# A change to a kernel

A Trainium2 kernel in raw Bass. Each change is traced through the code before it is run; then its result is given, and at the end why.

## The inputs

From the reference program:

~~~python
D_MODEL = 1024
BATCH = 1
SEQ = 256
DEPTH = 2
GRID_W = 64
CTX_LEN = 256
N_MOD = 9
D_FF = 2816
RMS_EPS = 1e-6
NEG_INF = -1e30
ROPE_THETA = 10000.0
N_MIX_GROUPS = 4
GROUP_W = D_MODEL // N_MIX_GROUPS
MIX_W = N_MIX_GROUPS * GROUP_W
MLA_HEADS = 4
MLA_NOPE = 64
MLA_ROPE = 32
MLA_V = GROUP_W // MLA_HEADS
MLA_Q_LORA = 256
MLA_KV_LORA = 128
MLA_QBLK = 128
NAT_HEADS = 4
NAT_HD = GROUP_W // NAT_HEADS
NAT_KR = 8
NAT_KC = 16
GDN_HEADS = 4
GDN_DK = 64
GDN_DV = GROUP_W // GDN_HEADS
GDN_CHUNK = 64
SSM_HEADS = 4
SSM_P = GROUP_W // SSM_HEADS
SSM_GROUPS = 2
SSM_STATE = 128
SSM_CHUNK = 128
CONV_K = 5
MLA_COLS = MLA_Q_LORA + MLA_KV_LORA + MLA_ROPE
NAT_COLS = 3 * GROUP_W
GDN_QK = GDN_HEADS * GDN_DK
GDN_QKV = 2 * GDN_QK + GDN_HEADS * GDN_DV
GDN_COLS = GDN_QKV + GROUP_W + 4 * GDN_HEADS
SSM_XBC = GROUP_W + 2 * SSM_GROUPS * SSM_STATE
SSM_COLS = GROUP_W + SSM_XBC + 2 * SSM_HEADS
IN_COLS = MLA_COLS + NAT_COLS + GDN_COLS + SSM_COLS
~~~

The reference program's inputs, by name, type and shape:

~~~text
x: float32 [1, 256, 1024]
c: float32 [1, 1024]
ctx: float32 [1, 256, 1024]
c_ctx: float32 [1024]
w_mod: float32 [2, 1024, 9216]
b_mod: float32 [2, 9216]
norm_g: float32 [2, 6, 1024]
ffn1_w1: float32 [2, 1024, 2816]
ffn1_w3: float32 [2, 1024, 2816]
ffn1_w2: float32 [2, 2816, 1024]
ffn2_w1: float32 [2, 1024, 2816]
ffn2_w3: float32 [2, 1024, 2816]
ffn2_w2: float32 [2, 2816, 1024]
w_in: float32 [2, 1024, 3256]
w_out: float32 [2, 1024, 1024]
mla_gq: float32 [2, 256]
mla_gkv: float32 [2, 128]
mla_wuq: float32 [2, 256, 384]
mla_wukv: float32 [2, 128, 512]
mla_gout: float32 [2, 256]
nat_rpb: float32 [2, 4, 15, 31]
nat_gout: float32 [2, 256]
gdn_conv_w: float32 [2, 5, 768]
gdn_a_log: float32 [2, 2, 4]
gdn_dt_bias: float32 [2, 2, 4]
gdn_gnorm: float32 [2, 64]
ssm_conv_w: float32 [2, 5, 768]
ssm_conv_b: float32 [2, 768]
ssm_a_log: float32 [2, 2, 4]
ssm_dt_bias: float32 [2, 2, 4]
ssm_d: float32 [2, 4]
ssm_gnorm: float32 [2, 256]
~~~

## The kernel

This version passes the check below. Parts that the changes do not touch are left out, as marked.

~~~python
from contextlib import ExitStack
import numpy as np
import concourse.bass as bass
from concourse import mybir
F32 = mybir.dt.float32
F32R = mybir.dt.float32r
ALU = mybir.AluOpType
ACT = mybir.ActivationFunctionType
AX = mybir.AxisListType.X
P = 128
RING = 4
SLOT = 8 * 272
# ... lines 13 to 15 left out
C_IDENT, C_ONES, C_TRI, C_NEG, C_HALF, C_NATM = 0, 128, 256, 512, 768, 896
C_COS, C_SIN, C_ROT, C_PAIR, C_LEV = 960, 1216, 1472, 1504, 1632
# ... lines 18 to 24 stand in the diff
    c[:, C_IDENT:C_IDENT + P] = j == i
    c[:, C_ONES:C_ONES + P] = 1.0
# ... lines 27 to 32 stand in the diff
    c[:, C_FLIP:C_FLIP + P] = (j // grid_w == i // grid_w) & (j % grid_w == grid_w - 1 - i % grid_w)
    q, k = grid_w - 1 - np.arange(P)[:, None] % grid_w, np.arange(grid_w)[None, :]
    first = np.clip(q - window // 2, 0, grid_w - window)
    c[:, C_NATM:C_NATM + grid_w] = np.where((k >= first) & (k < first + window), 0.0, NEG)
# ... lines 37 to 60 left out
def trunk(nc, out, consts, x, c, ctx, c_ctx, w_mod, b_mod, norm_g, ffn1_w1, ffn1_w3, ffn1_w2,
# ... lines 62 to 64 left out
    LAYERS, D, _ = w_in.shape
    KC = D // P
    FF = ffn1_w1.shape[2]
    FB = FF // P
    LAT, CTX = x.shape[1], ctx.shape[1]
    T = LAT + CTX
    HALF = CTX
    assert LAT == CTX == 256 and D == 1024 and FF == 2816
    NMOD = w_mod.shape[2] // D
# ... lines 74 to 76 left out
    MLA_SCALE, NAT_SCALE, GDN_SCALE = 96 ** -0.5, 64 ** -0.5, 64 ** -0.5
    PARTS = 2
    HB = FB // PARTS
    MOD_PIECES = NMOD * D // 256
    IN_PIECES = [[(1184, 256)], [(1440, 256)], [(1696, 256)], [(1952, 272)], [(2224, 256), (3248, 8)],
                 [(2480, 256)], [(2736, 256)], [(2992, 256)], [(0, 256)], [(256, 160)], [(416, 256)],
                 [(672, 256)], [(928, 256)]]
# ... lines 84 to 93 stand in the diff
                   (("out", l), OUT_PIECES, True)]
        stages += [((name, l, 1), count, True) for name, count in FFN_PIECES]
    PIECES, SPLIT, SPLIT_PIECE = {}, [], []
    def next_piece(name, is_split):
        PIECES.setdefault(name, []).append(len(SPLIT))
        SPLIT.append(len(SPLIT_PIECE) if is_split else None)
        if is_split:
            SPLIT_PIECE.append(len(SPLIT) - 1)
    for name, count, is_split in stages:
        for j in range(count):
# ... lines 104 to 109 stand in the diff
        MOD_PIECE += PIECES[place]
    FIRST_PIECES = [PIECES[name][0] for name in PIECES if name[0] in ("up0", "in")]
    def ffn_mod(l, f, part, j):
        place = MOD_AFTER.get((f"up{part}", l, f))
        if place is None or not 1 <= j <= MOD_PLAN[place]:
            return None
        return MOD_FIRST[place] + j - 1
    es = ExitStack()
    with es:
# ... lines 119 to 124 left out
        cst = sb("cst", [P, C_END])
# ... lines 126 to 129 left out
        modT = sb("modT", [P, LAYERS, NMOD * KC, 2])
        gpre = sb("gpre", [P, 3, KC, 2])
# ... lines 132 to 134 left out
        epsc = sb("epsc", [P, 2])
        std = sb("std", [P, 64])
        rst = sb("rst", [P, 64])
# ... lines 138 to 140 left out
        ps = [es.enter_context(nc.psum_tensor(f"bank{b}", [P, 512], F32)) for b in range(8)]
        sems = {}
        def sem(name):
            if name not in sems:
                sems[name] = es.enter_context(nc.semaphore(name))
            return sems[name]
        ident = cst[:, C_IDENT:C_IDENT + P]
        ones = cst[:, C_ONES:C_ONES + P]
# ... lines 149 to 153 left out
        def view(at, *shape, parts=slice(0, P)):
            n = int(np.prod(shape))
            v = arena[parts, at:at + n]
            if len(shape) == 1:
                return v
            names = "abcd"[:len(shape)]
            return v.rearrange(f"p ({' '.join(names)}) -> p {' '.join(names)}",
                               **{k: s for k, s in zip(names, shape)})
# ... lines 162 to 167 left out
        wh_in, wl_in = rounded("wh_in", 19584, 2, SLOT), rounded("wl_in", 23936, 2, SLOT)
        sq = view(16384, KC, T)
# ... lines 170 to 175 stand in the diff
        zgS = view(7232, NT, 264)
        cT = view(8288, 3, T)
# ... lines 178 to 231 left out
        weights_landed = [sem(f"weights_landed{s}") for s in range(RING)]
# ... lines 233 to 240 left out
        def linked(eng, s):
            count = [0]
            def link(ins):
                count[0] += 1
                ins.then_inc(s, 1)
                eng.wait_ge(s, count[0])
            return link
        pieces_done = sem("pieces_done")
        wh_ready, wl_ready = sem("wh_ready"), sem("wl_ready")
        uh_ready, ul_ready = sem("uh_ready"), sem("ul_ready")
        ul_pool, x_added = sem("ul_pool"), sem("x_added")
        post_ready, y_gained = sem("post_ready"), sem("y_gained")
        inverse_ready, inverse_spread = sem("inverse_ready"), sem("inverse_spread")
        hh_ready, hl_ready = sem("hh_ready"), sem("hl_ready")
        row_copied, row_turned, mod_copied = sem("row_copied"), sem("row_turned"), sem("mod_copied")
# ... lines 256 to 260 left out
        x_ready, x_squared, x_scaled = sem("x_ready"), sem("x_squared"), sem("x_scaled")
        u_dve, u_act = sem("u_dve"), sem("u_act")
        sums_ready, rms_ready = sem("sums_ready"), sem("rms_ready")
# ... lines 264 to 286 left out
        def att_units(l):
            tiles = range(NT) if l < LAYERS - 1 else (2, 3)
# ... lines 289 to 295 left out
        def first_out(l):
            return 0 if l < LAYERS - 1 else CTX
# ... lines 298 to 301 left out
        def state_only(l, n):
            return n * P < first_out(l)
# ... lines 304 to 310 stand in the diff
            return (2 * PARTS + 1) * KC * l + (0, PARTS * KC, (PARTS + 1) * KC)[j]
        def halves(l, after):
            return (0, 1) if l < LAYERS - 1 or not after else (1,)
        def pre_halves(l, j):
            return halves(l, j == 2)
        def post_halves(l, j):
            return halves(l, j >= 1)
        def after(l, j):
            return (l, j + 1) if j < 2 else (l + 1, 0)
        def tiles_of(hs):
            return [2 * h + i for h in hs for i in range(2)]
        def wait_x(eng, q, m):
            if m in POOL_ADDS:
                eng.wait_ge(x_added, len(POOL_ADDS) * q + POOL_ADDS.index(m) + 1)
            else:
# ... lines 326 to 336 stand in the diff
            bounds = [MOD_FIRST["mix", l]]
            for count in counts:
                bounds.append(bounds[-1] + count)
            assert bounds[-1] == bounds[0] + MOD_PLAN["mix", l]
            pieces = list(zip(bounds, bounds[1:]))
# ... lines 342 to 345 left out
        def _(sp):
            def piece(n, srcs):
                if n >= RING:
                    before = SPLIT[n - RING]
                    if before is None:
                        sp.wait_ge(pieces_done, n - RING + 1)
                    else:
                        sp.wait_ge(wl_ready, before + 1)
                for dst, src in srcs:
                    sp.dma_start(dst, src).then_inc(weights_landed[n % RING], 16)
            def cols(n, k, w):
                return ring[:, n % RING, 0:k * w].rearrange("p (k w) -> p k w", k=k)
            def mod_piece(g):
                l, p = divmod(g, MOD_PIECES)
                n = MOD_PIECE[g]
                src = rows(w_mod[l])[:, :, p * 256:(p + 1) * 256]
                piece(n, [(cols(n, KC, 256)[:, h:h + 4, :], src[:, h:h + 4, :]) for h in (0, 4)])
            def mod_pieces(place, first=0, last=None):
                if place not in MOD_PLAN:
                    return
                for g in range(MOD_FIRST[place] + first, MOD_FIRST[place] + (last or MOD_PLAN[place])):
                    mod_piece(g)
# ... lines 368 to 379 left out
            def ffn(l, f, w1, w3, w2):
                for part in range(PARTS):
# ... lines 382 to 387 stand in the diff
                        piece(n, down(j, n))
            sp.dma_start(cst[:, 0:C_LEV], consts[:, 0:C_LEV]).then_inc(head_in, 16)
            sp.dma_start(cst[:, C_FLIP:C_END], consts[:, C_FLIP:C_END]).then_inc(head_in, 16)
            sp.dma_start(crow[0:8, :], c_ctx.rearrange("(k p) -> k p", p=P)).then_inc(head_in, 16)
            sp.dma_start(crow[8:16, :], c[0].rearrange("(k p) -> k p", p=P)).then_inc(head_in, 16)
            mod_pieces(("start", 0), last=RING)
            for t in range(NT):
                src = (ctx if t < 2 else x)[0, (t % 2) * P:(t % 2 + 1) * P, :]
                sp.dma_start(xin[:, t, :], src).then_inc(params_in, 16)
            dmas = NT
            for l in range(LAYERS):
# ... lines 399 to 416 left out
                for dst, src in rows_of:
                    sp.dma_start(dst, src).then_inc(params_in, 16)
                dmas += len(rows_of)
            sp.dma_start(cst[:, C_LEV:C_FLIP], consts[:, C_LEV:C_FLIP]).then_inc(params_in, 16)
# ... lines 421 to 423 left out
            for l in range(LAYERS):
                ffn(l, 0, ffn1_w1, ffn1_w3, ffn1_w2)
                wi, wo = rows(w_in[l]), rows(w_out[l])
                for j, ranges in enumerate(IN_PIECES):
                    n = PIECES["in", l][j]
# ... lines 429 to 432 left out
                                     (dst[:, :, w:w + w1], wi[:, :, c1:c1 + w1])])
# ... lines 434 to 439 stand in the diff
                             ).then_inc(mla_w_in, 16)
                sp.dma_start(mlaw[:, 768:1280], mla_wukv[l]).then_inc(mla_w_in, 16)
                with nc.allow_non_contiguous_dma(reason="Toeplitz expansion of the window bias"):
                    for t in range(2):
                        for rq in range(2):
                            for h in range(NH):
# ... lines 446 to 448 left out
                                sp.dma_start(dst, src).then_inc(nat_bias_in, 16)
                mod_pieces(("mix", l), first=RING)
# ... lines 451 to 455 left out
            sp.wait_ge(sem("out_copied"), 4)
            sp.dma_start(out.rearrange("b (t p) n -> p (b t) n", p=P), view(0, 2, D)).then_inc(sem("stored"), 16)
            sp.wait_ge(sem("stored"), 16)
        @block.tensor
        def _(pe):
            meet = meeting(pe)
            def landed(n):
                pe.wait_ge(weights_landed[n % RING], 32 * (n // RING + 1))
            def setup():
                pe.wait_ge(params_in, 16 * PARAM_DMAS)
                pe.wait_ge(mod_copied, START_EARLY)
# ... lines 467 to 478 left out
            def mod_turn(g, bank):
                pe.wait_ge(row_copied, g + 1)
                for b in range(2):
                    turned = pe.matmul(bank[:, 256 + 2 * b:258 + 2 * b], mod_row[:, b * P:(b + 1) * P],
                                       cst[:, C_SEL:C_SEL + 2], start=True, stop=True)
                turned.then_inc(row_turned, 1)
            def mod_product(g, bank, bank_free):
                n = MOD_PIECE[g]
                landed(n)
                if bank_free:
                    pe.wait_ge(mod_copied, bank_free)
                for k in range(KC):
                    at = slice(32 * (k % 4), 32 * (k % 4) + 32)
                    product = pe.matmul(bank[at, 256:512], scT[:, 2 * k:2 * k + 32], ring[:, n % RING, k * 256:(k + 1) * 256],
                                        start=k < 4, stop=k >= 4)
                product.then_inc(pieces_done, 1)
            def mod_work(first, last, banks=(6,)):
                def bank(g):
                    return ps[banks[(g - first) % len(banks)]]
                for g in range(first, last):
                    mod_product(g, bank(g), g if g == first else max(g - len(banks) + 1, first))
                    if g > first and len(banks) == 2:
# ... lines 501 to 538 stand in the diff
                pe.matmul(bank, w_hi, x_lo, start=False, stop=False)
                return pe.matmul(bank, w_lo, x_hi, start=False, stop=last)
            def ffn(l, f, hs):
# ... lines 542 to 544 left out
                for part in range(PARTS):
                    g0 = FB * i + HB * part
                    for j, n in enumerate(PIECES[f"up{part}", l, f]):
                        b = SPLIT[n] % 2
                        pe.wait_ge(wl_ready, SPLIT[n] + 1)
# ... lines 550 to 553 left out
                        for g, k in order:
# ... lines 555 to 559 left out
                            if k == KC - 1:
                                last.then_inc((w1_done, pieces_done)[g], 1)
# ... lines 562 to 565 left out
                    for j, n in enumerate(PIECES[f"down{part}", l, f]):
                        b = SPLIT[n] % 2
                        pe.wait_ge(wl_ready, SPLIT[n] + 1)
# ... lines 569 to 575 left out
                        last.then_inc(pieces_done, 1)
            def proj(l):
                def product(n, k):
# ... lines 579 to 591 left out
                pe.wait_ge(wl_ready, SPLIT[PIECES["in", l][0]] + 1)
# ... lines 593 to 598 left out
                pe.drain().then_inc(pieces_done, 1)
                for n in range(2, NU):
                    j = UNITS[n][1]
                    if j != UNITS[n - 1][1]:
                        pe.wait_ge(wl_ready, SPLIT[PIECES["in", l][j]] + 1)
# ... lines 604 to 608 left out
                    if n == IN_LAST_UNIT[j]:
                        pe.drain().then_inc(pieces_done, 1)
                mod_work(*mix_pieces(l)["in"])
            def mla_prep(l):
# ... lines 613 to 616 left out
                pe.matmul(ps[7][:, :], ones, csq[:, 2, :], start=True, stop=True).then_inc(sem("c_sums"), 1)
                mods = mix_pieces(l)["mla"]
# ... lines 619 to 627 left out
                pe.wait_ge(mod_copied, mods[0][1])
# ... lines 629 to 646 left out
            def attention(l):
# ... lines 648 to 653 left out
                def scores(u):
# ... lines 655 to 666 left out
                    if biased:
                        last = pe.matmul(bank[:, CTX:T], flip, natb[:, t - 2, h, :], start=False, stop=True,
                                         skip_group_check=True)
                    last.then_inc(sem("att_scores"), 1)
                def turn(u):
                    _, t, _ = units[u]
# ... lines 673 to 731 left out
            def decays(bank, t, d, kind):
                last = pe.matmul(bank[:, :].rearrange("p (h n) -> p h n", h=NH), ident,
                                 negmask(d).unsqueeze(1).to_broadcast([P, NH, P]), start=True, stop=False,
                                 skip_group_check=True)
# ... lines 736 to 741 left out
            def invert(l):
                mods = mix_pieces(l)["invert"]
# ... lines 744 to 759 left out
                pe.wait_ge(mod_copied, mods[NT - 1][1])
# ... lines 761 to 788 left out
            def scan(l):
                for n in range(NT):
# ... lines 791 to 813 left out
                    mods = mix_pieces(l)["scan"][n]
# ... lines 815 to 841 left out
                    pe.wait_ge(mod_copied, mods[1])
# ... lines 843 to 863 left out
            def out_proj(l, hs):
                t0 = HALF * hs[0]
                for m in range(KC):
# ... lines 867 to 879 left out
                    if b == 1:
                        pe.drain().then_inc(pieces_done, 1)
# ... lines 882 to 891 left out
            pe.transpose(ps[1][:, 0:16], crow[0:16, :], ident[0:16, 0:16]).then_inc(cond_turned, 1)
# ... lines 893 to 898 left out
            pe.wait_ge(mod_copied, MOD_PLAN["start", 0])
# ... lines 900 to 920 left out
        def _(act):
# ... lines 922 to 924 left out
            def setup():
# ... lines 926 to 932 left out
                    A(xT[:, m, :], ps[(2 + m) % 8][:, :], ACT.Copy).then_inc(setup_copied, 1)
                for l in range(LAYERS):
                    link(A(gpar[:, l, 16:32], gpar[:, l, 16:32], ACT.Exp))
            def mod_row_out(g, bank):
                act.wait_ge(pieces_done, MOD_PIECE[g] + 1)
                if g:
                    act.wait_ge(row_turned, g)
                A(mod_row[:, :], bank[:, 256:512], ACT.Copy).then_inc(row_copied, 1)
            def mod_column_out(g, bank):
                l, p = divmod(g, MOD_PIECES)
                act.wait_ge(row_turned, g + 1)
                A(modT[:, l, 2 * p:2 * p + 2, :], bank[:, 256:260].rearrange("p (b v) -> p b v", b=2),
                  ACT.Copy).then_inc(mod_copied, 1)
            def mod_work(first, last, banks=(6,)):
                def bank(g):
                    return ps[banks[(g - first) % len(banks)]]
                for g in range(first, last):
                    if g > first and len(banks) == 2:
                        mod_column_out(g - 1, bank(g - 1))
                    mod_row_out(g, bank(g))
                    if g == last - 1 or len(banks) == 1:
                        mod_column_out(g, bank(g))
            def round_piece(n, floats, high=wh):
                act.wait_ge(weights_landed[n % RING], 32 * (n // RING + 1))
                if SPLIT[n] >= 2:
                    act.wait_ge(pieces_done, SPLIT_PIECE[SPLIT[n] - 2] + 1)
# ... lines 959 to 968 stand in the diff
                    act.wait_ge(post_ready, q + 1)
                act.wait_ge(y_sq, KC * q + m + 1)
                for h in hs:
                    y = uT[:, m, h * HALF:(h + 1) * HALF]
                    last = A(y, y, ACT.Copy, scale=gpost[:, j, m, h:h + 1])
                last.then_inc(y_gained, 1)
            def load_sqrt():
                A(small[:, 60:61], epsc[:, 0:1], ACT.Sqrt)
            def round_next(l, j):
                l2, j2 = after(l, j)
                if l2 == LAYERS:
                    return
                if j2 == 1:
                    act.wait_ge(pieces_done, PIECES["down1", l, 0][-1] + 1)
# ... lines 983 to 998 stand in the diff
                        act.wait_ge(x_scaled, 8 * p + m + 1)
                        A(u[:, m, 0:CTX], u[:, m, 0:CTX], ACT.Identity, scale=gpre[:, j, m, 0:1],
                          bias=modT[:, l, 3 * j * KC + m, 0:1]).then_inc(u_act, 1)
                    act.wait_ge(u_dve, 8 * p + m + 1)
                    if 0 in hs:
# ... lines 1004 to 1012 stand in the diff
                for part in range(PARTS):
                    up, down = PIECES[f"up{part}", l, f], PIECES[f"down{part}", l, f]
                    g0 = FB * i + HB * part
                    for j in range(HB):
                        if j < HB - 1:
                            round_piece(up[j + 1], 2048)
                        else:
                            round_piece(down[0], HB * P)
# ... lines 1021 to 1025 left out
                        if j and ffn_mod(l, f, part, j - 1) is not None:
                            mod_column_out(ffn_mod(l, f, part, j - 1), ps[6])
                        if ffn_mod(l, f, part, j) is not None:
                            mod_row_out(ffn_mod(l, f, part, j), ps[6])
                    if part == PARTS - 1:
                        load_sqrt()
                    for j in range(KC):
                        if j < KC - 1:
                            round_piece(down[j + 1], HB * P)
                        elif part + 1 < PARTS:
# ... lines 1036 to 1044 stand in the diff
                        to, b = unit[4]
                        if unit[1] == j and to == "cin":
                            act.wait_ge(conv_done, 12 * l + b + 1)
                            bias = prm[:, l, 180 + b - 6:181 + b - 6] if b >= 6 else 0.0
                            c = convT[:, b, first_of(l, unit[4]):T]
                            A(c, c, ACT.Silu, bias=bias)
# ... lines 1051 to 1054 left out
                for n, (kind, j, c0, w, (to, b)) in enumerate(UNITS):
# ... lines 1056 to 1059 left out
                    scale = 1.0
# ... lines 1061 to 1067 left out
                    elif to in ("cT", "nqkT"):
                        t0 = first_of(l, (to, b))
                        dst, src = {"cT": cT, "nqkT": nqkT}[to][:, b, t0:T], bank[:, t0:T]
                        scale = NAT_SCALE if to == "nqkT" and b < 2 else 1.0
# ... lines 1072 to 1075 left out
                    A(dst, src, ACT.Copy, scale=scale).then_inc(proj_copied, 1)
# ... lines 1077 to 1079 left out
            def mla_prep(l):
# ... lines 1081 to 1088 left out
                mods = mix_pieces(l)["mla"]
# ... lines 1090 to 1119 left out
            def scan_prep(l):
# ... lines 1121 to 1127 left out
                for b in range(4):
# ... lines 1129 to 1131 left out
                    A(qksq[:, b, a:T], ps[b][:, a:T], ACT.Sqrt, bias=epsc[:, 1:2] if b < 2 else epsc[:, 0:1],
                      scale=grow).then_inc(sem("qk_std"), 1)
                act.wait_ge(sem("gate_abs"), l + 1)
                A(gates[:, 2], gates[:, 1], ACT.Exp, scale=-1.0)
                A(gates[:, 7, :, 0:8], zgG[:, :, 256:264], ACT.Exp, scale=-1.0).then_inc(sem("gate_exp"), 1)
# ... lines 1137 to 1148 left out
            def exps(bank, dst, t, d, kind, s):
                for h in range(NH):
                    c0 = d * 8 + kind * 4 + h
                    last = A(dst[:, d, h * P:(h + 1) * P], bank[:, h * P:(h + 1) * P], ACT.Exp,
                             bias=gates[:, 1, t, c0:c0 + 1])
                last.then_inc(s, 1)
            def invert(l):
# ... lines 1156 to 1170 left out
                def spread(dst, src, t):
                    for q in range(4):
                        o = slice(32 * q, 32 * q + 32)
                        at = src[o, :, :].rearrange("p x (d t h) -> p d t h x", d=2, t=NT)
                        last = A(dst.rearrange("p d (h n) -> p d h n", h=NH)[o, :, :, o], at[:, :, t], ACT.Copy)
                    return last
                def place(t):
                    spread(UT[:, :, t, :], lane_c, t)
                    act.wait_ge(sem("tm_zero"), NT * l + t + 1)
                    spread(Tms[t % 2], lane_a, t).then_inc(sem("tu_set"), 1)
# ... lines 1181 to 1192 left out
            def scan(l):
                for n in range(NT):
# ... lines 1195 to 1200 left out
                    mods = mix_pieces(l)["scan"][n]
# ... lines 1202 to 1208 left out
                for b in range(4):
                    act.wait_ge(sem("scan_feature_major"), 4 * l + b + 1)
                    at = (195, 195, 193, 194)[b]
                    A(uT[:, 4 + b, t0:T], ps[b][:, t0:T], ACT.Copy, scale=prm[:, l, at:at + 1])
            def out_proj(l, hs):
                t0 = HALF * hs[0]
                for j in range(OUT_PIECES):
                    round_piece(PIECES["out", l][j], 2048)
                    if j == 0:
                        for m in range(KC):
                            A(uh[:, m, t0:T], uT[:, m, t0:T], ACT.Copy).then_inc(uh_ready, 1)
                    for m in range(2 * j - 4, 2 * j - 2):
# ... lines 1221 to 1227 stand in the diff
                    act.wait_ge(sem("out_turned"), i + 1)
                    A(view(i * 512, 512), ps[i][:, :], ACT.Copy).then_inc(sem("out_copied"), 1)
# ... lines 1230 to 1259 left out
        def _(dve):
            meet = meeting(dve)
            link = linked(dve, sem("dve_link"))
            V = nc.vector
            TT, STT, TS = V.tensor_tensor, V.scalar_tensor_tensor, V.tensor_scalar
# ... lines 1265 to 1268 left out
            def setup():
                V.memset(epsc[:, 0:1], EPS)
                V.memset(epsc[:, 1:2], EPS * GDN_SCALE ** -2).then_inc(sem("const_set"), 1)
                for n in range(GATE_CREDIT):
                    V.memset(small[:, 52 + n:53 + n], 0.0).then_inc(gated, 1)
                    V.memset(small[:, 54 + n:55 + n], 0.0).then_inc(hl_ready, 1)
                for n in range(Y_CREDIT):
                    V.memset(small[:, 56 + n:57 + n], 0.0).then_inc(y_copied, 1)
            def split_rest(n, floats, parts=(wh, wl)):
                dve.wait_ge(wh_ready, SPLIT[n] + 1)
                if n - 1 in FIRST_PIECES:
                    dve.wait_ge(wl_ready, SPLIT[n])
                at = ring[:, n % RING, 0:floats]
                high, low = parts
                b = SPLIT[n] % 2
                TT(low[:, b, 0:floats], at, high[:, b, 0:floats].bitcast(F32), ALU.subtract
                   ).then_inc(wl_ready, 1)
            def neg_a():
                for l in range(LAYERS):
                    link(TS(gpar[:, l, 16:32], gpar[:, l, 16:32], -1.0, None, ALU.mult))
            def part(l, i):
                return modT[:, l, i * KC:(i + 1) * KC, :]
            def pre_gains(l, j):
                dve.wait_ge(mod_copied, MOD_PIECES * l + 12 * j + 8)
                both = modT[:, l, 3 * j * KC:(3 * j + 2) * KC, :]
                link(TT(both, both, wide(prm[:, l, 3 * j * KC:(3 * j + 2) * KC], 2), ALU.add))
                g = wide(prm[:, l, 72 + 2 * j * KC:72 + (2 * j + 1) * KC], 2)
                link(STT(gpre[:, j], part(l, 3 * j + 1), 1.0, g, ALU.add, ALU.mult))
                V.memset(small[:, 58:59], 0.0).then_inc(mod_ready, 1)
            def post_gains(l, j):
                dve.wait_ge(mod_copied, MOD_PIECES * l + 12 * j + 12)
                gate = part(l, 3 * j + 2)
                link(TT(gate, gate, wide(prm[:, l, (3 * j + 2) * KC:(3 * j + 3) * KC], 2), ALU.add))
                g = wide(prm[:, l, 72 + (2 * j + 1) * KC:72 + (2 * j + 2) * KC], 2)
# ... lines 1303 to 1310 stand in the diff
                hs = pre_halves(l, j)
                t0 = HALF * hs[0]
                p, n = 3 * l + j, 6 * l + 2 * j
                u, high, low = (u_in, uTh, ul_in) if j == 1 else (uT, uh, ul)
# ... lines 1315 to 1332 stand in the diff
            def y_block(q, j, m, y1, y, t0):
                dve.wait_ge(y_copied, y1 + Y_CREDIT)
                if m >= 2:
                    dve.wait_ge(y_summed, (KC - 2) * q + m - 1)
                dst = yacc if m == 0 else ysq_of(j)
                TT(dst[:, t0:T], y, y, ALU.mult).then_inc(y_sq, 1)
                if 1 <= m < KC - 1:
                    dve.wait_ge(y_sq, KC * q + m + 1)
                    TT(yacc[:, t0:T], yacc[:, t0:T], ysq_of(j)[:, t0:T], ALU.add).then_inc(y_summed, 1)
            def postnorm(l, j, hs):
                t0 = HALF * hs[0]
                q, n = 3 * l + j, 6 * l + 2 * j + 1
                norm(n, hs)
                dve.wait_ge(inverse_spread, n + 1)
                for m in range(KC + 1):
                    if m < KC:
                        y = uT[:, m, t0:T]
                        dve.wait_ge(y_gained, KC * q + m + 1)
                        TT(y, y, ps[POST_BANK][:, t0:T], ALU.mult).then_inc(y_scaled, 1)
                    if m and m - 1 not in POOL_ADDS:
                        dve.wait_ge(y_scaled, KC * q + m)
                        x = xT[:, m - 1, t0:T]
                        TT(x, x, uT[:, m - 1, t0:T], ALU.add).then_inc(x_ready, 1)
            def ffn(l, f, hs):
# ... lines 1357 to 1359 left out
                for part in range(PARTS):
                    up, down = PIECES[f"up{part}", l, f], PIECES[f"down{part}", l, f]
                    g0 = FB * i + HB * part
                    for j in range(HB):
                        if j < HB - 1:
                            split_rest(up[j + 1], 2048)
                        else:
                            split_rest(down[0], HB * P)
                        dve.wait_ge(pieces_done, up[j] + 1)
                        dve.wait_ge(silu_done, g0 + j + 1)
                        ht = silu_t[:, j % 2, t0:T]
                        TT(ht, ht, ps[2 * (j % 2) + 1][:, t0:T], ALU.mult).then_inc(gated, 1)
                        dve.wait_ge(hh_ready, g0 + j + 1)
                        TT(hl[:, j, t0:T], ht, hh[:, j, t0:T].bitcast(F32), ALU.subtract).then_inc(hl_ready, 1)
                    if part == PARTS - 1:
                        post_gains(l, 2 * f)
                    for j in range(KC):
                        if j < KC - 1:
                            split_rest(down[j + 1], HB * P)
                        elif part + 1 < PARTS:
                            split_rest(PIECES[f"up{part + 1}", l, f][0], 2048)
                        dve.wait_ge(pieces_done, down[j] + 1)
                        y = uT[:, j, t0:T]
                        bank = ps[Y_BANKS[j % 2]][:, t0:T]
                        if part == 0:
                            V.tensor_copy(y, bank).then_inc(y_copied, 1)
                        else:
                            TT(y, y, bank, ALU.add).then_inc(y_copied, 1)
                        if part == PARTS - 1:
                            y_block(q, 2 * f, j, y0 + KC * part + j + 1, y, t0)
                postnorm(l, 2 * f, hs)
# ... lines 1391 to 1408 left out
            def mla_prep(l):
# ... lines 1410 to 1442 left out
                TT(nb, nb, mask, ALU.add).then_inc(sem("bias_masked"), 1)
            def attention(l):
# ... lines 1445 to 1447 left out
                def top(u):
                    _, t, _ = units[u]
# ... lines 1450 to 1453 left out
                def copy(u):
                    _, t, _ = units[u]
# ... lines 1456 to 1461 left out
                def scale(u):
# ... lines 1463 to 1482 left out
                sums = small[:, 24:32].rearrange("p (m t) -> p m t", m=2)[:, :, a:a + n]
                V.tensor_reduce(sums, att_sq[:, :, a:a + n, :], AX, ALU.add).then_inc(sem("att_sums"), 1)
# ... lines 1485 to 1490 left out
            def scan_prep(l):
# ... lines 1492 to 1494 left out
                for w, raw in enumerate((zgG[:, :, 264:272], zgS[:, :, 256:264])):
                    for d in range(2):
                        bias = gpar[:, l, d * 8 + w * 4:d * 8 + w * 4 + 4].unsqueeze(1).to_broadcast([P, NT, 4])
# ... lines 1498 to 1560 left out
            def lanes(l):
# ... lines 1562 to 1567 left out
                for j in range(31):
                    n, w = 31 - j, j + 1
                    product = lane_p[:, 0:n * w].rearrange("p (x c) -> p x c", x=n)
# ... lines 1571 to 1676 left out
            def add_out(n, ts, out_tm, from_state, within, tmp, egc, done):
                for d in range(2):
                    o = slice(d * 256, d * 256 + 256)
                    first = n % 2 == 0
# ... lines 1681 to 1690 left out
                last.then_inc(done, 1)
# ... lines 1692 to 1730 left out
        def _(pool):
# ... lines 1732 to 1737 left out
            def split_first(n, floats, parts=(wh, wl)):
                pool.wait_ge(wh_ready, SPLIT[n] + 1)
                pool.wait_ge(wl_ready, SPLIT[n])
# ... lines 1741 to 1744 left out
            def postnorm(l, j, hs):
                t0 = HALF * hs[0]
                for m in POOL_ADDS:
                    pool.wait_ge(y_scaled, KC * (3 * l + j) + m + 1)
                    x = xT[:, m, t0:T]
                    G.tensor_tensor(x, x, uT[:, m, t0:T], ALU.add).then_inc(x_added, 1)
# ... lines 1751 to 1755 left out
            def prenorm(l, j):
                low_rest(l, j, HALF * pre_halves(l, j)[0], *((u_in, uTh, ul_in) if j == 1 else (uT, uh, ul)))
            G.memset(scT[:, :], 0.0).then_inc(sem("sc_zero"), 1)
            meet()
            for l in range(LAYERS):
# ... lines 1761 to 1767 left out
                pool.wait_ge(u_dve, 8 * (3 * l + 2))
# ... lines 1769 to 1840 left out
~~~

## The check

Each version is built for the chip and then run in the instruction-level simulator with its race detector on. The run must end, and the outputs must be finite and agree with the reference within bounds. A version can fail by a data race, a semaphore race, a deadlock, NaN or inf, wrong values, a read of memory that it has not written, or a refusal by the build. The simulator fills memory that was never written with NaN and refuses most reads of bytes that still belong to an earlier tile.

## Change 1, to the kernel above

~~~diff
--- before.py
+++ after.py
@@ -18,7 +18,8 @@
 C_FLIP = C_LEV + 2 * len(LEVELS) * P
 C_DIR = C_FLIP + P
 C_SEL = C_DIR + 2
-C_END = C_SEL + 2
+C_TILE = C_SEL + 2
+C_END = C_TILE + 4
 def constants(grid_w, window, theta, rope, lat):
     c = np.zeros((P, C_END), np.float32)
     j, i = np.arange(P)[:, None], np.arange(P)[None, :]
@@ -27,6 +28,8 @@
     for d, keep in enumerate((j <= i, j >= i)):
         c[:, C_TRI + d * P:C_TRI + (d + 1) * P] = keep
         c[:, C_NEG + d * P:C_NEG + (d + 1) * P] = np.where(keep, 0.0, NEG)
+    for tile in range(4):
+        c[32 * tile, C_TILE + tile] = 1.0
     for v in range(2):
         c[:, C_SEL + v] = np.arange(P) % 32 == v
     c[:, C_PAIR:C_PAIR + P] = (j // 64) == (i // 64)
@@ -84,10 +87,13 @@
     IN_WIDTH = [sum(w for _, w in ranges) for ranges in IN_PIECES]
     OUT_PIECES = D // 256
     FFN_PIECES = [(f"{way}{part}", count) for part in range(PARTS) for way, count in (("up", HB), ("down", KC))]
-    MOD_PLAN = {("start", 0): 8, ("ffn0", 0): 9, ("ffn1", 0): 3, ("mix", 0): 36, ("mix", 1): 16}
+    MOD_PLAN = {("start", 0): 8, ("ffn0", 0): 9, ("ffn1", 0): 3, ("gap0", 0): 5, ("mix", 0): 21, ("gap1", 0): 5,
+                ("gap2", 0): 5, ("gap0", 1): 5, ("mix", 1): 11}
     assert sum(MOD_PLAN.values()) == LAYERS * MOD_PIECES
     stages = [(("start", 0), MOD_PLAN["start", 0], False)]
     MOD_AFTER = {("up0", 0, 0): ("ffn0", 0), ("up1", 0, 0): ("ffn1", 0)}
+    GAP_BEFORE = {("in", 0): ("gap0", 0), ("up0", 0, 1): ("gap1", 0), ("up0", 1, 0): ("gap2", 0),
+                  ("in", 1): ("gap0", 1)}
     for l in range(LAYERS):
         stages += [((name, l, 0), count, True) for name, count in FFN_PIECES]
         stages += [(("in", l), len(IN_PIECES), True), (("mix", l), MOD_PLAN["mix", l], False),
@@ -104,6 +110,9 @@
             next_piece(name, is_split)
             if name in MOD_AFTER and 1 <= j <= MOD_PLAN[MOD_AFTER[name]]:
                 next_piece(MOD_AFTER[name], False)
+            if name in GAP_BEFORE and j == 0:
+                for _ in range(MOD_PLAN[GAP_BEFORE[name]]):
+                    next_piece(GAP_BEFORE[name], False)
     MOD_FIRST, MOD_PIECE = {}, []
     for place, count in MOD_PLAN.items():
         MOD_FIRST[place] = len(MOD_PIECE)
@@ -170,6 +179,7 @@
         silu_t = view(27648, 2, T)
         sq_in, u_in = view(8192, KC, T), view(0, KC, T)
         ul_spare = view(7680, T)
+        root, inverse = view(28160, P), view(28288, P)
         yacc = view(28672, T)
         convT = view(0, 12, T)
         zgG = view(6144, NT, 272)
@@ -304,7 +314,7 @@
         def outputs_before(l, n):
             return NT * l + n - sum(state_only(l, i) for i in range(n))
         POOL_ADDS = (2, 5)
-        POST_BANK, PRE_BANK, NORM_AT = 5, 4, 56
+        POST_BANK, PRE_BANK = 5, 4
         def split_before(l, j):
             return KC * (4 * l + {0: 0, 1: 1, "out": 2, 2: 3}[j])
         def y_before(l, j):
@@ -326,11 +336,17 @@
                 eng.wait_ge(x_ready, (KC - len(POOL_ADDS)) * q + m + 1 - sum(a < m for a in POOL_ADDS))
         def wait_low(eng, l, j, k):
             eng.wait_ge(ul_pool if k % 2 else ul_ready, split_before(l, j) // 2 + k // 2 + 1)
+        def gap_mods(l, j):
+            place = (f"gap{j}", l)
+            first = MOD_FIRST.get(place, 0)
+            return list(range(first, first + MOD_PLAN.get(place, 0)))
+        def quadrants(hs):
+            return slice(64 * hs[0], P)
         def ysq_of(j):
             return silu_t[:, 0, :] if j == 1 else ul_spare
         def squares_of(j):
             return sq_in if j == 1 else sq
-        MIX_PIECES = ((2, 3, 3, 4, 1, 1, 1, 2, 2, 5), (1, 2, 2, 2, 1, 1, 1, 0, 0, 6))
+        MIX_PIECES = ((0, 2, 2, 2, 1, 1, 1, 1, 1, 4), (0, 1, 2, 2, 1, 1, 0, 0, 0, 4))
         def mix_pieces(l):
             counts = list(MIX_PIECES[l])
             counts[7:9] = [counts[7]] * NT + [counts[8]] * NT
@@ -382,6 +398,8 @@
                     up, down = up_srcs(rows(w1[l]), rows(w3[l]), part), down_srcs(rows(w2[l]), part)
                     for j, n in enumerate(PIECES[f"up{part}", l, f]):
                         piece(n, up(j, n))
+                        if j == 0:
+                            mod_pieces(GAP_BEFORE.get((f"up{part}", l, f)))
                         if ffn_mod(l, f, part, j) is not None:
                             mod_piece(ffn_mod(l, f, part, j))
                     for j, n in enumerate(PIECES[f"down{part}", l, f]):
@@ -434,6 +452,8 @@
                     else:
                         (c0, w), = ranges
                         piece(n, [(dst[:, h:h + 4, :], wi[:, h:h + 4, c0:c0 + w]) for h in (0, 4)])
+                    if j == 0:
+                        mod_pieces(GAP_BEFORE[("in", l)])
                 mod_pieces(("mix", l), last=RING)
                 sp.wait_ge(pieces_done, PIECES["in", l][-1] + 1)
                 sp.dma_start(mlaw[:, 0:768].rearrange("p (k n) -> p k n", k=2), rows(mla_wuq[l])
@@ -501,38 +521,57 @@
                         mod_turn(g - 1, bank(g - 1))
                     if g == last - 1 or len(banks) == 1:
                         mod_turn(g, bank(g))
-            def spread(n, bank, tiles):
+            def spread(n, bank, hs):
                 pe.wait_ge(inverse_ready, n + 1)
-                for i in tiles:
+                at = quadrants(hs)
+                for i in tiles_of(hs):
                     last = pe.matmul(bank[:, i * P:(i + 1) * P],
-                                     rst[:, NORM_AT + i:NORM_AT + i + 1].to_broadcast([P, P]), ident,
-                                     start=True, stop=True)
+                                     cst[at, C_TILE + i:C_TILE + i + 1].to_broadcast([P - at.start, P]),
+                                     inverse[at, :], start=True, stop=True)
                 last.then_inc(inverse_spread, 1)
-            def token_sums(bank, squares, tiles, first, last):
-                for i in tiles:
-                    done = pe.matmul(bank[:, 2 * i:2 * i + 2], squares[:, i * P:(i + 1) * P], ones[:, 0:2],
-                                     start=first and i == tiles[0], stop=last, skip_group_check=True)
+            def token_sums(bank, squares, hs, first, last):
+                for i in tiles_of(hs):
+                    done = pe.matmul(bank[32 * i:32 * i + 32, 0:P], ones[:, 0:32], squares[:, i * P:(i + 1) * P],
+                                     start=first, stop=last)
                 return done
-            def prenorm(l, j):
-                tiles = tiles_of(pre_halves(l, j))
-                n = 6 * l + 2 * j
+            def prenorm(l, j, mods=()):
+                hs = pre_halves(l, j)
+                turn = None
+                left = list(mods)
                 for m in range(KC):
                     pe.wait_ge(x_squared, 8 * (3 * l + j) + m + 1)
-                    done = token_sums(ps[PRE_BANK], squares_of(j)[:, m, :], tiles, m == 0, m == KC - 1)
+                    done = token_sums(ps[PRE_BANK], squares_of(j)[:, m, :], hs, m == 0, m == KC - 1)
+                    if left and m % 2 == 0:
+                        g = left.pop(0)
+                        if turn is not None:
+                            mod_turn(turn, mod_bank(turn))
+                        mod_product(g, mod_bank(g), g - 1)
+                        turn = g
                 done.then_inc(sums_ready, 1)
-                spread(n, ps[PRE_BANK], tiles)
-            def postnorm(l, j):
-                tiles = tiles_of(post_halves(l, j))
-                n, q = 6 * l + 2 * j + 1, 3 * l + j
+                if turn is not None:
+                    mod_turn(turn, mod_bank(turn))
+                spread(6 * l + 2 * j, ps[PRE_BANK], hs)
+                if turn is not None:
+                    pe.wait_ge(mod_copied, turn + 1)
+            def mod_bank(g):
+                return ps[0 if g % 2 else 6]
+            def postnorm(l, j, mods):
+                hs = post_halves(l, j)
+                q = 3 * l + j
+                for g in mods:
+                    mod_product(g, mod_bank(g), g)
                 pe.wait_ge(y_summed, (KC - 2) * (q + 1))
-                token_sums(ps[POST_BANK], yacc, tiles, True, False)
+                token_sums(ps[POST_BANK], yacc, hs, True, False)
                 pe.wait_ge(y_sq, KC * (q + 1))
-                token_sums(ps[POST_BANK], ysq_of(j), tiles, False, True).then_inc(sums_ready, 1)
-                spread(n, ps[POST_BANK], tiles)
+                token_sums(ps[POST_BANK], ysq_of(j), hs, False, True).then_inc(sums_ready, 1)
+                for g in mods:
+                    mod_turn(g, mod_bank(g))
+                spread(6 * l + 2 * j + 1, ps[POST_BANK], hs)
             def gap(l, j):
-                postnorm(l, j)
+                mods = gap_mods(l, j)
+                postnorm(l, j, mods[:1])
                 if after(l, j)[0] < LAYERS:
-                    prenorm(*after(l, j))
+                    prenorm(*after(l, j), mods[1:])
             def split_product(bank, w_parts, x_parts, first, last):
                 (w_hi, w_lo), (x_hi, x_lo) = w_parts, x_parts
                 pe.matmul(bank, w_hi, x_hi, start=first, stop=False)
@@ -959,10 +998,8 @@
                 A(high[:, SPLIT[n] % 2, 0:floats], ring[:, n % RING, 0:floats], ACT.Copy).then_inc(wh_ready, 1)
             def norm(n, bank, hs):
                 act.wait_ge(sums_ready, n + 1)
-                a = 2 * hs[0]
-                sums = bank[:, 2 * a:8].rearrange("p (t n) -> p t n", n=2)[:, :, 0]
-                A(std[:, NORM_AT + a:NORM_AT + 4], sums, ACT.Sqrt, bias=epsc[:, 0:1], scale=1.0 / D
-                  ).then_inc(rms_ready, 1)
+                at = quadrants(hs)
+                A(root[at, :], bank[at, 0:P], ACT.Sqrt, bias=epsc[at, 0:1], scale=1.0 / D).then_inc(rms_ready, 1)
             def gain(l, j, m, hs):
                 q = 3 * l + j
                 if m == 0:
@@ -983,16 +1020,28 @@
                     round_piece(PIECES["in", l2][0], KC * IN_WIDTH[0], wh_in)
                 else:
                     round_piece(PIECES["up0", l2, j2 // 2][0], 2048)
-            def prenorm(l, j):
+            def mod_bank(g):
+                return ps[0 if g % 2 else 6]
+            def prenorm(l, j, mods=()):
                 hs = pre_halves(l, j)
                 t0 = HALF * hs[0]
                 p = 3 * l + j
                 u, high = (u_in, uTh) if j == 1 else (uT, uh)
+                left = list(mods)
+                column = None
                 for m in range(KC):
                     if p:
                         wait_x(act, p - 1, m)
                     A(squares_of(j)[:, m, t0:T], xT[:, m, t0:T], ACT.Square).then_inc(x_squared, 1)
+                    if left and m % 2 == 1:
+                        g = left.pop(0)
+                        if column is not None:
+                            mod_column_out(column, mod_bank(column))
+                        mod_row_out(g, mod_bank(g))
+                        column = g
                 norm(6 * l + 2 * j, ps[PRE_BANK], hs)
+                if column is not None:
+                    mod_column_out(column, mod_bank(column))
                 act.wait_ge(mod_ready, p + 1)
                 for m in range(KC):
                     if 0 in hs:
@@ -1004,9 +1053,17 @@
                         act.wait_ge(u_act, 8 * p + m + 1)
                     A(high[:, m, t0:T], u[:, m, t0:T], ACT.Copy).then_inc(uh_ready, 1)
             def gap(l, j):
-                norm(6 * l + 2 * j + 1, ps[POST_BANK], post_halves(l, j))
+                mods = gap_mods(l, j)
+                hs = post_halves(l, j)
+                for g in mods[:1]:
+                    mod_row_out(g, mod_bank(g))
+                norm(6 * l + 2 * j + 1, ps[POST_BANK], hs)
+                for m in range(KC - 2, KC):
+                    gain(l, j, m, hs)
+                for g in mods[:1]:
+                    mod_column_out(g, mod_bank(g))
                 if after(l, j)[0] < LAYERS:
-                    prenorm(*after(l, j))
+                    prenorm(*after(l, j), mods[1:])
             def ffn(l, f, hs):
                 t0 = HALF * hs[0]
                 i = 2 * l + f
@@ -1036,9 +1093,8 @@
                             round_piece(PIECES[f"up{part + 1}", l, f][0], 2048)
                         else:
                             round_next(l, 2 * f)
-                        if part == PARTS - 1 and j:
+                        if part == PARTS - 1 and 1 <= j < KC - 1:
                             gain(l, 2 * f, j - 1, hs)
-                gain(l, 2 * f, KC - 1, hs)
             def proj(l):
                 def convolved(j):
                     for n, unit in enumerate(UNITS):
@@ -1221,7 +1277,7 @@
                         if m >= 0:
                             gain(l, 1, m, hs)
                 round_next(l, 1)
-                for m in range(2 * OUT_PIECES - 4, KC):
+                for m in range(2 * OUT_PIECES - 4, KC - 2):
                     gain(l, 1, m, hs)
             def store():
                 for i in range(4):
@@ -1303,8 +1359,8 @@
                 STT(gpost[:, j], gate, 1.0 if j == 1 else 0.5, g, ALU.mult, ALU.mult).then_inc(post_ready, 1)
             def norm(n, hs):
                 dve.wait_ge(rms_ready, n + 1)
-                at = slice(NORM_AT + 2 * hs[0], NORM_AT + 4)
-                V.reciprocal(rst[:, at], std[:, at]).then_inc(inverse_ready, 1)
+                at = quadrants(hs)
+                V.reciprocal(inverse[at, :], root[at, :]).then_inc(inverse_ready, 1)
             def split_in(l, j):
                 split_rest(PIECES["in", l][j], KC * IN_WIDTH[j], (wh_in, wl_in))
             def prenorm(l, j):
@@ -1315,18 +1371,16 @@
                 pre_gains(l, j)
                 norm(n, hs)
                 dve.wait_ge(inverse_spread, n + 1)
-                for m in range(KC + 2):
+                for m in range(KC + 1):
                     if m < KC:
                         if p:
                             wait_x(dve, p - 1, m)
                         TT(u[:, m, t0:T], xT[:, m, t0:T], ps[PRE_BANK][:, t0:T], ALU.mult).then_inc(x_scaled, 1)
-                    if 1 <= m <= KC:
-                        dve.wait_ge(x_scaled, 8 * p + m)
+                        dve.wait_ge(x_scaled, 8 * p + m + 1)
+                        TS(u[:, m, CTX:T], u[:, m, CTX:T], gpre[:, j, m, 1:2],
+                           modT[:, l, 3 * j * KC + m, 1:2], ALU.mult, ALU.add).then_inc(u_dve, 1)
+                    if m % 2 == 1:
                         b = m - 1
-                        TS(u[:, b, CTX:T], u[:, b, CTX:T], gpre[:, j, b, 1:2],
-                           modT[:, l, 3 * j * KC + b, 1:2], ALU.mult, ALU.add).then_inc(u_dve, 1)
-                    if m >= 2 and m % 2 == 0:
-                        b = m - 2
                         dve.wait_ge(uh_ready, split_before(l, j) + b + 1)
                         TT(low[:, b, t0:T], u[:, b, t0:T], high[:, b, t0:T].bitcast(F32), ALU.subtract
                            ).then_inc(ul_ready, 1)
~~~

### Trace

1. Hunks in order, no judgement.
- `C_TILE`, `C_END`: four more columns of `cst`; `constants` sets a 1 at row 32·tile, column `C_TILE + tile`.
- `MOD_PLAN` gains gap0/gap1/gap2 of layer 0 and gap0 of layer 1, 5 each; mix becomes 21 and 11. `GAP_BEFORE` is added, and the piece loop puts gap pieces after piece 0 of the named stage.
- `root` and `inverse` views at 28160 and 28288, in the arena.
- `NORM_AT` goes; `gap_mods` and `quadrants` arrive; `MIX_PIECES` is smaller.
- SP: gap pieces are loaded after up0[0] or in[0].
- PE: `spread`, `token_sums`, `prenorm`, `postnorm` and `gap` are rewritten, with mod products in banks 0 and 6; semaphores `pieces_done`, `row_copied`, `row_turned`, `mod_copied`.
- ACT: `norm` writes `root`; `prenorm` and `gap` take mod rows and columns; gains 6 and 7 move into `gap`.
- DVE: `norm` is the reciprocal root to inverse; the prenorm loop is reshaped.

2. Plan counts. 8+9+3+5+21+5+5+5+11 = 72 = 2·36. The running starts are 0, 8, 17, 20, 25, 46, 51, 56, 61, in execution order. mix 0: counts 0,2,2,2,1,1,1, then 1 four times, 1 four times, 4 = 9+8+4 = 21. mix 1: 0,1,2,2,1,1,0, then zeros, then 4 = 11. Both satisfy `assert bounds[-1] == ...`.

3. Constants. `cst[:, C_FLIP:C_END]` is loaded at the head, so `C_TILE` has landed with it. For hs=(1,), `quadrants` is 64..127 and the selector rows for tiles 2 and 3 are 64 and 96, inside it. Closed.

4. Norm arithmetic. `token_sums` puts tile i's sums on partitions 32i..32i+31, columns 0..127, from `ones[:, 0:32]`. Does `start=first` for one tile clear another's partial sums? The Trainium skill's PSUM page says the clear covers the bank in the quadrants written; each tile owns one quadrant, so no clash. `spread` then has K = 128 or 64 rows, one of them weighted 1, so out[:, token] is inverse[32i, token] on all partitions. For hs=(0,1) all of 0..127 are written before being read; for (1,) only 64..127 are used.

5. Arena overlap. `silu_t` is 27648..28671, so both new views lie in its second half; `ysq_of(1)` is the first half, 27648..28159. `wl_in` is 23936 + 4352 = up to 28288, so `root` overlaps slot 1's floats 2048..2175. Only the 272 and 264 column pieces (2176 and 2112 floats) reach there; piece 0 has 2048. Those later splits follow the prenorm's `V.reciprocal` through `inverse_spread`, the u chain and proj. `root` is rewritten only after `sums_ready`, which PE posts after its earlier `inverse_ready` wait; `inverse` is rewritten after DVE's `inverse_spread` wait. What else the mixer keeps there is in omitted lines.

6. Numbering of the gap pieces. Let n0 be the number of in[0] of layer 0. The loop runs `next_piece(name, is_split)` giving n0, then five `next_piece(GAP_BEFORE[name], False)` giving n0+1..n0+5. `MOD_PIECE += PIECES[place]`, so MOD_PIECE[20] = n0+1. SP loads in the same order, so slot use matches. SP for n0+5 waits `pieces_done` ≥ n0+2, since SPLIT[n0+1] is None.

7. In which order are they consumed? Every reader treats `pieces_done` as a running count equal to piece number plus one. Before gap(0,0), pieces 0..n0-1 are consumed: the last one, down1[7], has `last.then_inc(pieces_done, 1)`, and DVE's `dve.wait_ge(pieces_done, down[j] + 1)` with down[7] = n0-1 takes n0 as the value meaning its bank is full. So the count is n0. in[0] is counted only in `proj`, by `pe.drain().then_inc(pieces_done, 1)` after `wait_ge(wl_ready, SPLIT[PIECES["in", l][0]] + 1)`, that is after the gap.

8. Is the count ahead through some hidden increment? A count ahead by one would let DVE read a down bank early and let `mod_row_out` copy a bank early in the ffn0 pieces, where the order up[j], mod, up[j+1] agrees with consumption. The passing code relies on the exact value. The new hunks add no other increment.

9. First gap by hand, l=0, j=0, mods = [20,21,22,23,24].
- PE `postnorm(0, 0, [20])`: `mod_product(20, ps[6], 20)`. `landed(n0+1)` is satisfiable: SP piece n0+1 needs only the split or completion of n0-3. `mod_copied` ≥ 20 comes from the earlier 20 mods. The product increments: `pieces_done` = n0+1.
- PE goes on with the token sums, posts `sums_ready`, then `mod_turn(20)`: `pe.wait_ge(row_copied, 21)`.
- ACT `gap`: `mod_row_out(20, ps[6])` starts with `act.wait_ge(pieces_done, MOD_PIECE[20] + 1)`, i.e. ≥ n0+2.

10. Can the count reach n0+2? The next increments are `mod_product(21)` in `prenorm`, behind `mod_turn(20)` on PE's in-order queue, or proj's drain, later still. PE waits for `row_copied` = 21, which only ACT's copy in `mod_row_out(20)` posts; ACT waits for `pieces_done` = n0+2. Neither wait can be met: a two-engine cycle. DVE stops too at `rms_ready`, since ACT's `norm` sits behind the blocked wait, and SP stops at n0+5 (it also needs n0+2).

11. Do the sums stall earlier? `y_sq` and `y_summed` come from DVE, gated on down pieces and `y_copied`, without the moved gains. PE reaches `mod_turn` in any case; were it to stop sooner it would still be stopped.

12. Remaining places. Gains 6 and 7 run before DVE's m=6, 7 `y_gained` waits, in order on ACT. `x_scaled` wait then `TS` in the same m turn is linked. The DVE low split at odd m uses b = 0,2,4,6 and waits `uh_ready`, whose ACT side needs `u_dve` of b, already posted. In `prenorm`, products at m = 0,2,4,6 and ACT rows at m = 1,3,5,7 would each carry the same one-short count; gap1 and gap2 repeat it, since up0[0] precedes their pieces.

13. Forecast: the norm rewrite looks sound on the printed lines, but the gap pieces are numbered after a piece that is consumed after them, so ACT waits for one completion more than PE can give. This is met at the first gap on every schedule, before any value can be wrong. The version should hang.

Verdict before the run: it deadlocks (chance of passing: 4 in 100).

### Result

The version deadlocked.

~~~text
DeadlockException: Deadlock detected!
simulate(): machine quiescent with 49 timeline(s) still parked — deadlock:
  core 0 I-13445: parked on SemWait { wait: SyncWait { sync_type: semaphore, id: 105, ant_name: Some("pieces_done"), wait_mode: sem_ge_imm, wait_value: Some(60), wait_reg: None }, receive_overhead_ns: 4 }
  core 0 I-16117: parked on SemWait { wait: SyncWait { sync_type: semaphore, id: 136, ant_name: Some("rms_ready"), wait_mode: sem_ge_imm, wait_value: Some(2), wait_reg: None }, receive_overhead_ns: 7 }
  core 0 I-19186: parked on SemWait { wait: SyncWait { sync_type: semaphore, id: 144, ant_name: Some("y_scaled"), wait_mode: sem_ge_imm, wait_value: Some(3), wait_reg: None }, receive_overhead_ns: 35 }
[cut]
~~~

## Trying a fix

Steps 7 to 10 found this. I-13445 is ACT in `mod_row_out(20, ...)`: 60 is 58 + 2, with 58 as in[0]'s number, while PE's count stands at 59. I-16117 (`rms_ready` 2, DVE) and I-19186 (`y_scaled` 3, Pool) follow. Readers need completion-order counts; `FIRST_PIECES` adjacency needs split order.

~~~diff
--- before.py
+++ after.py
@@ -118,4 +118,9 @@
         MOD_FIRST[place] = len(MOD_PIECE)
         MOD_PIECE += PIECES[place]
+    DONE = [n + 1 for n in range(len(SPLIT))]
+    for name, place in GAP_BEFORE.items():
+        DONE[PIECES[name][0]] += len(PIECES[place])
+        for n in PIECES[place]:
+            DONE[n] -= 1
     FIRST_PIECES = [PIECES[name][0] for name in PIECES if name[0] in ("up0", "in")]
     def ffn_mod(l, f, part, j):
@@ -365,5 +370,5 @@
                     before = SPLIT[n - RING]
                     if before is None:
-                        sp.wait_ge(pieces_done, n - RING + 1)
+                        sp.wait_ge(pieces_done, DONE[n - RING])
                     else:
                         sp.wait_ge(wl_ready, before + 1)
@@ -974,5 +979,5 @@
                     link(A(gpar[:, l, 16:32], gpar[:, l, 16:32], ACT.Exp))
             def mod_row_out(g, bank):
-                act.wait_ge(pieces_done, MOD_PIECE[g] + 1)
+                act.wait_ge(pieces_done, DONE[MOD_PIECE[g]])
                 if g:
                     act.wait_ge(row_turned, g)
@@ -995,5 +1000,5 @@
                 act.wait_ge(weights_landed[n % RING], 32 * (n // RING + 1))
                 if SPLIT[n] >= 2:
-                    act.wait_ge(pieces_done, SPLIT_PIECE[SPLIT[n] - 2] + 1)
+                    act.wait_ge(pieces_done, DONE[SPLIT_PIECE[SPLIT[n] - 2]])
                 A(high[:, SPLIT[n] % 2, 0:floats], ring[:, n % RING, 0:floats], ACT.Copy).then_inc(wh_ready, 1)
             def norm(n, bank, hs):
@@ -1333,5 +1338,5 @@
             def split_rest(n, floats, parts=(wh, wl)):
                 dve.wait_ge(wh_ready, SPLIT[n] + 1)
-                if n - 1 in FIRST_PIECES:
+                if SPLIT_PIECE[SPLIT[n] - 1] in FIRST_PIECES:
                     dve.wait_ge(wl_ready, SPLIT[n])
                 at = ring[:, n % RING, 0:floats]
@@ -1420,5 +1425,5 @@
                         else:
                             split_rest(down[0], HB * P)
-                        dve.wait_ge(pieces_done, up[j] + 1)
+                        dve.wait_ge(pieces_done, DONE[up[j]])
                         dve.wait_ge(silu_done, g0 + j + 1)
                         ht = silu_t[:, j % 2, t0:T]
~~~

The first gap product now meets ACT's wait for 59, and the four in `prenorm` meet 60 to 63; in[0] completes at 64. Slot and `wh` reuse and the DVE bank read follow the same counts, and DVE's second split again waits for Pool's first. Later totals are unchanged. Risk remains in left-out readers of `pieces_done`, in bank 6 or 0 still being read when a gap product writes it, and in hidden tenants of `root` and `inverse`. Chance of passing: 66 in 100.

The patched version passed the check.

The run confirms that the first gap's cycle is gone and that the build and the race detector accept the patch; it was not run on a chip. `DONE` cures the fault and gives up neither the gap products nor the order of loading. The `FIRST_PIECES` hunk and the `round_piece` and DVE waits were not tested alone. That Pool makes the first split rests on a left-out caller.

## Why change 1 failed

A wait that takes a piece's number plus one as its count needs exactly the lower-numbered pieces to be completed before that piece; otherwise the count must come from the order of completion, as in `DONE`. Before the change every mod piece was numbered in the order consumed, which protected the same waits. The rule comes from the code. A chip would hang too, since each engine stops at a wait that no instruction can meet.

The trace in hindsight. The forecast was right, and the cycle between PE and ACT in steps 9 and 10, which decides it, holds. Step 10's claim that SP stops at n0+5 rested on left-out lines: n0+4 needs in[0]'s `wl_ready`, whose caller is not printed.

The trace missed two latent faults and a test that lapsed. After the gap pieces, `if n - 1 in FIRST_PIECES` no longer makes DVE's split of in[1] wait for in[0]'s `wl_ready` increment. And for a stage such as `up0` the gap products alone would meet DVE's `dve.wait_ge(pieces_done, up[j] + 1)` at j = 0, before up0[0] is complete. In the same way the gap products alone would meet the wait in `round_piece` that guards the rounded parts of in[0] or up0[0], so that in an `up0` stage ACT could write piece 2 over a part that PE has still to read. The patched version mends all three, though no run showed any of them. Step 5's doubt about other mixer data over `root` and `inverse` met no complaint in the passing run.

To carry over. When work is inserted between the loading and the consumption of a numbered piece, check every wait that turns a piece number into a count against the order in which the pieces are consumed, and every test on the neighbouring number n-1.
